# A change to a kernel

A Trainium2 kernel in raw Bass. Each change is traced through the code before it is run; then its result is given, and at the end why.

## The inputs

From the reference program:

~~~python
D_MODEL = 1024
BATCH = 1
SEQ = 512
DEPTH = 1
HEAD_DIM = 64
FOX_HEADS = 8
NSA_HEADS = 8
NSA_KV_HEADS = 2
CMP_BLOCK = 32
CMP_STRIDE = 16
CMP_HIDDEN = 256
SLC_BLOCK = 64
SLC_TOPK = 16
WINDOW = 512
Q_BLOCK = 128
N_GROUPS = 4
EXPERTS_PER_GROUP = 4
N_EXPERTS = N_GROUPS * EXPERTS_PER_GROUP
TOP_K_IN_GROUP = 2
D_EXPERT = 512
RMS_EPS = 1e-6
NEG_INF = -1e30
FORCE_SCORE = 1e4
FOX_W = FOX_HEADS * HEAD_DIM
NSA_W = NSA_HEADS * HEAD_DIM
NSA_KV_W = NSA_KV_HEADS * HEAD_DIM
IN_COLS = (FOX_W, FOX_W, FOX_W, FOX_HEADS,
           NSA_W, NSA_KV_W, NSA_KV_W, NSA_KV_W, NSA_KV_W, NSA_KV_W, NSA_KV_W, 3 * NSA_HEADS,
           D_MODEL, D_MODEL)
D_IN = sum(IN_COLS)
GRID_W = 64
EPS = 1e-6
NEG_INF_2 = -1e30
NA_HEADS = 8
NA_HEAD_DIM = 64
NA_WIN_H = 8
NA_WIN_W = 16
NA_QBLOCK_W = 16
NA_BAND_W = NA_QBLOCK_W + NA_WIN_W
NA_WIDTH = NA_HEADS * NA_HEAD_DIM
MLA_HEADS = 8
MLA_QK_NOPE = 64
MLA_QK_ROPE = 32
MLA_V_DIM = 64
MLA_Q_LORA = 256
MLA_KV_LORA = 128
MLA_QBLOCK = 128
def setup_inputs(seed=0):
    out = dict(first_inputs(seed))
    for name, value in second_inputs(seed + 1).items():
        if name != "x":
            out[name + "_2"] = value
    return out
def setup_inputs(seed=0):
    import zlib
    import numpy as np
    out = dict(_drawn_inputs(seed))
    spreads = {}
    factors = {'fox_q_g': 8.0,
     'fox_k_g': 4.316,
     'nsa_q_g': 8.0,
     'nsa_k_g': 7.517,
     'cmp_k_pos': 2.889,
     'b_group': 2.86,
     'b_router': 8.0,
     'mla_q_norm_g_2': 2.893,
     'ffn2_post_g_2': 3.368}
    for name, (base, spread) in spreads.items():
        noise = np.random.default_rng([zlib.crc32(name.encode()), seed]).standard_normal(out[name].shape)
        drawn = base * np.exp(spread * noise) if base else spread * noise
        out[name] = __import__('jax').numpy.asarray(drawn.astype(out[name].dtype))
    for name, factor in factors.items():
        out[name] = (out[name] * factor).astype(out[name].dtype)
    return out
~~~

## The kernel

This version passes the check below. Parts that the changes do not touch are left out, as marked.

~~~python
import numpy as np
P = 128
T, D = 512, 1024
NT = T // P
KD = D // P
H, DH = 8, 64
NE, NG, EPG, FE = 16, 4, 4, 512
NSLOT_BLOCKS = (2 * T + NE * (P - 1)) // P
F = 2816
NF = F // P
NCMP = 31
NEG = -1e30
# ... lines 13 to 158 left out
def build_blocks(nc, w, out):
# ... lines 160 to 178 left out
    X_AT, H_AT, G_AT, RAW_AT, HT_AT, A_AT = 0, 4096, 8192, 10240, 22528, 30720
# ... lines 180 to 207 left out
    xres, hn, gain = whole(X_AT, NT, D), whole(H_AT, NT, D), whole(G_AT + D, D)
# ... lines 209 to 252 left out
    Xb, Yb, rt = carve(0, D), carve(6144, D), carve(15360, 2048)
    Yt = [carve(7168, 2 * D), carve(9216, 2 * D), whole(HT_AT, 2 * D), whole(HT_AT + 2 * D, 2 * D)]
# ... lines 255 to 283 left out
    o2_part = carve(4096, NT, D)
    psum = nc.alloc_psum_tensor("psum", [P, 8, 512], f32)
    ps = [psum[:, i, :] for i in range(8)]
    Xn = nc.dram_tensor("x_normed", (T, D), f32, kind="Internal").ap()
    Ya = nc.dram_tensor("y_assigned", (2 * T, D), f32, kind="Internal").ap()
    Rp = nc.dram_tensor("rpb_padded", (H * 15, 64), f32, kind="Internal").ap()
    names = """rows_in0 rows_in1 rows_in2 rows_in3 early0 early1 early2 early3 ident_in const_in col_in0 cols_late moe0 moe1 moe2 moe3 moe4 moe5 moe6 moe7 moe8 moe9 moe10 moe11
# ... lines 291 to 341 left out
    def unit_in(u):
        return (s[f"early{u}"], 32) if u < EARLY else (raw_in[u % RAW], 32 * ((u - EARLY) // RAW + 1))
# ... lines 344 to 383 left out
    def make_phase(name):
# ... lines 385 to 389 left out
        for pair in range(len(heads) // 2):
# ... lines 391 to 395 left out
            for br in branches:
# ... lines 397 to 400 left out
                for i in range(NT):
                    for e_, h in enumerate(both):
                        st = dict(u=u, g=2 * pair + e_, e=e_, first=i == 0, last=i == NT - 1, mask=False, gate=None,
                                  table=None, shift=0, scale=-1.0, rows=P, dst=P * i, rot=None, j0=2 * (pair % 2) if kind == "na" else 0,
# ... lines 405 to 415 left out
                        elif br == "cmp":
                            st.update(lhsT=half(nqT, h)[:, h // 2, P * i:P * i + P], rhs=half(kcT, h)[:, kv, :], keys=NCMP,
                                      blocks=[(0, NCMP)], rows=NCMP, table=c_("cmp_dist"), shift=NCMP * i,
# ... lines 419 to 481 left out
    def attend_pe(pe, ph, table=None, fill=None):
# ... lines 483 to 487 left out
        for d in range(rounds + LAG):
# ... lines 489 to 518 left out
            for m in range(2 * (d - LAG), 2 * (d - LAG) + 2):
                if 0 <= m:
# ... lines 521 to 525 left out
                    for j, (c0, rows) in enumerate(st["blocks"]):
                        mm = nc.tensor.transpose(bank[0:rows, P * j:P * j + P], pbuf[:, c0:c0 + rows], ident)
# ... lines 528 to 591 left out
    def attend_act(act, ph, evac, table=None, fill=None, split=None):
# ... lines 593 to 597 left out
        for d in range(rounds + LAG):
# ... lines 599 to 603 left out
            for m in range(2 * (d - LAG), 2 * (d - LAG) + 2):
                if 0 <= m:
# ... lines 606 to 610 left out
                    nj, rows = len(st["blocks"]), st["rows"]
                    src = ps[2 + st["e"]][0:rows, 0:P * nj].rearrange("p (j q) -> p j q", j=nj)
                    nc.scalar.activation(PT[0:rows, st["e"], st["j0"]:st["j0"] + nj, st["dst"]:st["dst"] + P], src, ACT.Copy)\
# ... lines 614 to 670 left out
    with block, nc.allow_non_contiguous_dma(reason="gains of heads and outputs, a column each"):
        @block.sync
        def _(sp):
# ... lines 674 to 688 left out
            for t in range(NT):
                sp.dma_start(xres[:, t, :], w["x"][0, t * P:(t + 1) * P, :]).then_inc(s[f"rows_in{t}"], 16)
                if t == 1:
                    feed(0)
            sp.wait_ge(s["rows_in3"], 16)
            feed(1)
            sp.dma_start(const[:, P:masks], w["consts"][:, P:masks]).then_inc(s["const_in"], 16)
            for u in range(2, AT_MIX):
                feed(u)
            for u in range(AT_MIX, AT_OUT + 2):
                feed(u)
            sp.wait_ge(s["pt_psum"], len(first["steps"]))
            for t in range(NT):
                sp.dma_start(xres[:, t, :], w["x"][0, t * P:(t + 1) * P, :]).then_inc(s[f"rows_in{t}"], 16)
            for u in range(AT_OUT + 2, AT_FFN1):
                feed(u)
            sp.wait_ge(s["gate_scaled"], 16)
            sp.dma_start(const[:, masks:NCONST], w["consts"][:, masks:NCONST]).then_inc(s["const_in"], 16)
            def expert_unit(b, i, e):
                n, slot, _ = moe_unit(b, i)
                name, h = (("w_gate", i) if i < 2 else ("w_up", i - 2) if i < 4 else ("w_down", i - 4))
                if isinstance(n, int) and n >= 12 and b < STATIC:
                    sp.wait_ge(s["moe_lo"], 2 * (n - 11))
                elif not isinstance(n, int):
                    sp.wait_ge(s["moe_lo"], 2 * (n - 5))
                if isinstance(e, int):
                    src = w[name][0][e, :, :].rearrange("(p c) f -> p c f", p=P)
                else:
                    src = w[name][0][ds(e, 1), :, :].rearrange("o (p c) f -> p (o c) f", p=P)
                c = src.shape[1] // 2
                sp.dma_start(moe_raw[slot].rearrange("p (c f) -> p c f", c=c), src[:, c * h:c * h + c, :])\
                    .then_inc(moe_in[slot], 16)
            for i in range(4):
                if i == 0:
                    sp.wait_ge(s["pv_psum"], len(first["units"]))
                if i == 3:
                    sp.wait_ge(s["mixed"], 16)
                expert_unit(0, i, 0)
            for b in range(1, STATIC):
                for i in range(6):
                    n = moe_unit(b, i)[0]
                    if n in (4, 5):
                        sp.wait_ge(s["split_lo"], AT_OUT + n - 1)
                    if n == 6:
                        for t in range(NT):
                            sp.wait_ge(s["hn_ready"], t + 1)
                            sp.dma_start(Xn[t * P:(t + 1) * P, :], hn[:, t, :]).then_inc(s["xn_out"], 16)
                        sp.wait_ge(s["route_psum"], 1)
                    if n == 10:
                        sp.wait_ge(s["xn_out"], 16 * NT)
                    expert_unit(b, i, b if i < 4 else b - 1)
            sp.wait_ge(s["routed"], 1)
            last = last_block(sp)
            def expert(b):
                return sp.value_load(isml[0:1, ds(b - STATIC + 51, 1)], min_val=0, max_val=NE - 1)
            with sp.Fori(STATIC, last + 1) as b:
                e = expert(b)
                for i in range(4):
                    expert_unit(b, i, e)
                before = expert(b - 1)
                for i in range(4, 6):
                    expert_unit(b, i, before)
            final = expert(last)
            for i in range(2):
                n, slot, _ = moe_unit(last + 1, i)
                sp.wait_ge(s["moe_lo"], 12 * last + 2 * i)
                src = w["w_down"][0][ds(final, 1), :, :].rearrange("o (p c) f -> p (o c) f", p=P)
                sp.dma_start(moe_raw[slot].rearrange("p (c f) -> p c f", c=2), src[:, 2 * i:2 * i + 2, :])\
                    .then_inc(moe_in[slot], 16)
            def ffn_half(g, name, at, behind=None):
                gu, first_chunk, u0 = w[name + "_w_gu_2"][0], HALF * g, at + UNITS * g
                def gate_up_unit(v, i):
                    u = u0 + v
                    sp.wait_ge(s["split_lo"], i + (u - RAW + 1))
                    for k in range(2):
                        src = gu[:, ds(i * P + ((first_chunk + v) * P + k * F), P)].rearrange("(c p) n -> p c n", p=P)
                        sp.dma_start(piece(u, 1024 * k, src), src).then_inc(raw_in[u % RAW], 16)
                for v in range(3):
                    if v == RAW and behind:
                        behind()
                    feed(u0 + v)
                with sp.Fori(0, 2) as i:
                    for q in range(4):
                        gate_up_unit(3 + q, 4 * i)
                for v in range(HALF, UNITS):
                    feed(u0 + v)
            sp.wait_ge(s["moe_lo"], 156)
# ... lines 776 to 783 stand in the diff
                feed(u)
                if u == AT_MID + 9:
                    for r in range(4):
                        if r % 2 == 0:
                            sp.wait_ge(s["z2_evac"], 6 + r)
                        for b, band in enumerate((0, 8, 24, 32)):
                            src = v2[64 * (r % 2) + band:64 * (r % 2) + band + 32, :, :]
                            sp.dma_start(Vband[32 * r:32 * r + 32, b, :].rearrange("p (j n) -> p j n", j=2),
                                         src[:, r // 2:r // 2 + 3:2, :]).then_inc(s["band_in"], 16)
                    sp.wait_ge(s["z2_psum"], 16)
                    sp.dma_start(rope_t, w["consts"][:, NCONST + NLIST:NCONST + NLIST + T]).then_inc(s["const_in"], 16)
            ffn_half(0, "ffn2", AT_FFN2)
            ffn_half(1, "ffn2", AT_FFN2)
            for t in range(NT - 1):
                sp.wait_ge(s["res_ready"], 4 * 4 + t + 1)
                sp.dma_start(out[0, t * P:(t + 1) * P, :], xres[:, t, :]).then_inc(s["out_dma"], 16)
            for h in range(2):
                sp.wait_ge(s["res_ready"], 4 * 4 + NT + h)
                sp.dma_start(out[0, (NT - 1) * P:NT * P, 512 * h:512 * h + 512], xres[:, NT - 1, 512 * h:512 * h + 512])\
                    .then_inc(s["out_dma"], 16)
            sp.wait_ge(s["out_dma"], 16 * (NT + 1))
        @block.gpsimd
        def _(pool):
            steps_done = counter()
            def chained(ins):
                steps_done[0] += 1
                ins.then_inc(s["pool_step"], 1)
                pool.wait_ge(s["pool_step"], steps_done[0])
            gains = ["norm_ffn_g", "ffn1_post_g_2", "mix_post_g_2", "ffn2_post_g_2"]
            def load_gain(k):
                if k:
                    pool.wait_ge(s["gain_used"], k)
                pool.dma_start(gain, w[gains[k]].partition_broadcast(P)[:, 0, :]).then_inc(s["gain_in"], 16)
            def gain_column(k, name, sem):
                pool.dma_start(gain_col[k], w[name].rearrange("a (c p) -> p (a c)", p=P)).then_inc(s[sem], 16)
            def premultiplied(n):
                pool.wait_ge(s["gain_in"], 16 * (n + 1))
                pool.wait_ge(s["sumsq"], 4 * (1 + 2 * n) + 2)
                nc.gpsimd.tensor_tensor(hn[:, 0, :], hn[:, 0, :], gain, ALU.mult).then_inc(s["premul_pool"], 1)
            gain_column(0, "norm_mix_g", "col_in0")
            pool.wait_ge(s["rows_in3"], 16)
            pool.wait_ge(s["early0"], 32)
            for k, name in enumerate(("fox_q_g", "fox_k_g", "nsa_q_g", "nsa_k_g")):
                for a in (0, 64):
                    pool.dma_start(gcol[a:a + 64, k:k + 1], w[name].rearrange("a d -> d a")).then_inc(s["head_gain_in"], 16)
            for k, name in enumerate(("cmp_k_pos", "cmp_v_pos")):
                pool.dma_start(pos_raw[16 * k:16 * k + 16, :], w[name][0].rearrange("(c two) d -> c (two d)", two=2))\
                    .then_inc(s["pos_in"], 16)
            pool.dma_start(forget, w["b_forget"].partition_broadcast(P)[:, 0, :]).then_inc(s["misc_in"], 16)
            pool.dma_start(small[:, 526:526 + 4], w["b_group"].partition_broadcast(P)[:, 0, :]).then_inc(s["misc_in"], 16)
            pool.dma_start(small[:, 530:530 + 16], w["b_router"].partition_broadcast(P)[:, 0, :]).then_inc(s["misc_in"], 16)
            for k, name in enumerate(("cmp_k_w2", "cmp_v_w2")):
                pool.dma_start(cmp_w2[:, k, :, :], w[name][0].rearrange("(c p) d -> p c d", p=P)).then_inc(s["misc_in"], 16)
            pool.dma_start(small[:, 600:856], w["mla_q_norm_g_2"].partition_broadcast(P)[:, 0, :]).then_inc(s["misc_in"], 16)
            pool.dma_start(small[:, 856:984], w["mla_kv_norm_g_2"].partition_broadcast(P)[:, 0, :]).then_inc(s["misc_in"], 16)
            for k, name in ((2, "ffn1_pre_g_2"), (3, "mix_pre_g_2"), (4, "ffn2_pre_g_2")):
                gain_column(k, name, "cols_late")
            for k, name in enumerate(("na_out_norm_g_2", "mla_out_norm_g_2")):
                pool.dma_start(small[:, 984 + 4 * k:988 + 4 * k], w[name].rearrange("a (c p) -> p (a c)", p=P))\
                    .then_inc(s["misc_in"], 16)
            pool.dma_start(w_route[:, :, 0:4], w["w_group"][0].rearrange("(c p) n -> p c n", p=P)).then_inc(s["route_in"], 16)
            pool.dma_start(w_route[:, :, 4:20], w["w_router"][0].rearrange("(c p) n -> p c n", p=P))\
                .then_inc(s["route_in"], 16)
            for g, last in enumerate((4, 8, 16, 24)):
                pool.wait_ge(s["z_evac"], last)
                if g:
                    pool.wait_ge(s["sq_used"], g)
                if g < 3:
                    nc.gpsimd.tensor_tensor(sq, zs[g], zs[g], ALU.mult).then_inc(s["sq_done"], 1)
                else:
                    chained(nc.gpsimd.tensor_tensor(sq[:, :, 0:P], zc[:, :, 256:384], zc[:, :, 256:384], ALU.mult))
                    nc.gpsimd.tensor_tensor(sq[:, :, P:2 * P], zd[:, :, 0:P], zd[:, :, 0:P], ALU.mult)\
                        .then_inc(s["sq_done"], 1)
            attend_pool(pool, first)
            pool.wait_ge(s["mixed"], 16)
            load_gain(0)
            pool.dma_start(listc, w["consts"][:, NCONST:NCONST + NLIST]).then_inc(s["list_in"], 16)
            x_bound, y_bound = pool.to_reg(T - 1), pool.to_reg(2 * T - 1)
            def gather(index):
                pool.indirect_dma_start(Xb, None, Xn[:, :], bass.IndirectOffsetOnAxis(ap=index, axis=0),
                                        bounds_check=x_bound, oob_is_err=False).then_inc(s["x_slot"], 16)
            def scatter(index):
                pool.indirect_dma_start(Ya[:, :], bass.IndirectOffsetOnAxis(ap=index, axis=0), Yb, None,
                                        bounds_check=y_bound, oob_is_err=False).then_inc(s["y_out"], 16)
            def column(now, b):
                nc.gpsimd.tensor_tensor(now, isml[:, ds(b, 1)], isml[:, 49:50], ALU.add).then_inc(s["columns"], 1)
            def pause(k):
                nc.gpsimd.tensor_tensor(sums[:, k:k + 1], sums[:, 2:3], sums[:, 2:3], ALU.mult).then_inc(s["columns"], 1)
            pool.wait_ge(s["listed"], 2)
            pool.wait_ge(s["xn_out"], 16 * NT)
            gather(x_list[:, 0:1])
            for b in range(STATIC):
                pool.wait_ge(s["xtr_psum"], 2 * b + 2)
                gather(x_list[:, b + 1:b + 2])
                if b > 1:
                    pool.wait_ge(s["yb_high"], b - 1)
                    scatter(y_list[:, b - 2:b - 1])
            pool.wait_ge(s["routed"], 1)
            last = last_block(pool)
            nc.gpsimd.memset(isml[:, 49:50], 0).then_inc(s["columns"], 4 * STATIC)
            pool.wait_ge(s["columns"], 4 * STATIC)
            with pool.Fori(STATIC, last + 1) as b:
                pool.wait_ge(s["y_out"], 16 * b - 32)
                column(y_now, b - 2)
                pool.wait_ge(s["xtr_psum"], 2 * b + 2)
                column(x_now, b + (NB1 + 1))
                pool.wait_ge(s["columns"], 4 * b + 2)
                pause(0)
                gather(x_now)
                pool.wait_ge(s["yb_high"], b - 1)
                pause(1)
                scatter(y_now)
            column(isml[:, 48:49], last - 1)
            pool.wait_ge(s["x_slot"], 16 * last + 32)
            column(x_now, last)
            pool.wait_ge(s["columns"], 4 * last + 6)
            pause(3)
            pool.wait_ge(s["yb_high"], last)
            pause(4)
            scatter(isml[:, 48:49])
# ... lines 904 to 909 stand in the diff
            pool.dma_start(rpbs[0:120, 16:47], w["na_rpb_2"][0].rearrange("h a b -> (h a) b")).then_inc(s["rpb_moved"], 16)
            pool.wait_ge(s["rpb_moved"], 16)
            pool.dma_start(Rp, rpbs[0:120, :]).then_inc(s["rpb_moved"], 16)
            pool.wait_ge(s["rpb_moved"], 32)
            for h in range(H):
                for r in range(8):
                    src = bass.AP(tensor=Rp.tensor, offset=Rp.offset + 64 * (15 * h + r), ap=[[1, 16], [64, 8], [1, 48]])
                    pool.dma_start(xrev[16 * r:16 * r + 16, h, :].rearrange("p (j u) -> p j u", j=8), src)\
                        .then_inc(s["xrev_in"], 16)
            def add_squares(k, pairs):
                pool.wait_ge(s["o_sq"], pairs)
                nc.gpsimd.tensor_tensor(sq_sum[k], sq_sum[k], sq_new[k], ALU.add).then_inc(s["sq_added"], 1)
            def between(m):
                if m == 24:
                    pool.wait_ge(s["tab_psum"], 2 * H)
                    nc.gpsimd.memset(zero_tab, 0.0).then_inc(s["mla_tab"], 1)
                if m == 40:
                    pool.wait_ge(s["pt_psum"], second["n0"] + 2 * MLA_AT)
                    load_gain(2)
                if m in (26, 30, 54, 62):
                    add_squares(m // 32, 2 + 4 * (m // 32) + (m % 32 == 30))
            attend_pool(pool, second, between)
            premultiplied(2)
            load_gain(3)
        @block.tensor
        def _(pe):
            def keep_busy(bank, n, cols=512):
                for _ in range(n):
                    nc.tensor.matmul(bank[:, 512 - cols:512], ident, upper[:, 0:cols], start=True, stop=True)
            def raw_features(k, ready, between=0):
                for t in range(NT):
                    if t:
                        keep_busy(ps[KD - 1], between, P)
                    ready(t)
                    for c in range(KD):
                        mm = nc.tensor.transpose(ps[c][:, P * t:P * t + P], xres[:, t, P * c:P * c + P], ident)
                        if t == NT - 1:
                            mm.then_inc(s["ht_psum"], 1)
            def row_factor(k, bank):
                pe.wait_ge(s["diag_ready"], LATE.index(k) + 1)
                nc.tensor.matmul(bank, upper[:, 768:896], row_of[k], start=True, stop=True).then_inc(s["row_psum"], 1)
            def to_features(k, ready=None):
                for t in range(NT):
                    pe.wait_ge(s["hn_ready"], t + 1)
                    for half_ in range(2):
                        for c in range(4):
                            mm = nc.tensor.transpose(ps[2 * t + half_][:, P * c:P * c + P],
                                                     hn[:, t, P * (4 * half_ + c):P * (4 * half_ + c) + P], ident)
                        mm.then_inc(s["ht_psum"], 1)
            pe.wait_ge(s["ident_in"], 16)
            raw_features(0, lambda t: pe.wait_ge(s[f"rows_in{t}"], 16))
            def project(n, cols):
                for h in range(2):
                    u = 2 * n + h
                    pe.wait_ge(s["split_lo"], u + 1)
                    for t in range(NT):
                        j = 4 * n + t
                        if h == 0 and j >= 4:
                            pe.wait_ge(s["z_evac"], j - 3)
                        for c in range(4):
                            k = 4 * h + c
                            if n == 0 and t == 0:
                                pe.wait_ge(s["hT_low_ready"], k + 1)
                            mm = products(ps[j % 4][:, 0:cols], hT_hi[:, k, P * t:P * t + P], hT_lo[:, k, P * t:P * t + P],
                                          *weights(u, cols * c, cols), k == 0, k == KD - 1)
                        if h:
                            mm.then_inc(s["z_psum"], 1)
                    if h == 0:
                        mm.then_inc(s["unit_done"], 1)
                    if n == 0 and h:
                        pe.wait_ge(s["pos_in"], 32)
                        nc.tensor.transpose(ps[7][:, 0:32], pos_raw, ident[0:32, 0:32]).then_inc(s["pos_psum"], 1)
                        pe.wait_ge(s["const_in"], 16)
                        row_factor(0, ps[6])
                    if n == 5 and h == 0:
                        pe.wait_ge(s["z_evac"], 20)
                        heads_to_features(zc, [("tr_evac", 8 + p_ + 1) for p_ in range(2)])
            def heads_to_features(src, free):
                for p_, (sem, value) in enumerate(free):
                    pe.wait_ge(s[sem], value)
# ... lines 990 to 1456 left out
        def _(act):
# ... lines 1458 to 1505 left out
            def post_squares(evacuated):
                warm()
                for t in range(NT):
                    act.wait_ge(s["f_evac"], evacuated(t))
                    nc.scalar.activation(arena[:, t * D:t * D + D], hn[:, t, :], ACT.Square, accum_out=ss[:, t:t + 1])\
                        .then_inc(s["sumsq"], 1)
                root(rstd[:, 0:NT])
            def tail_squares(evacuated):
                def square(t, a, b, dst):
                    at = TAIL + (0, 1, 0, 2)[t] * D
                    return nc.scalar.activation(arena[:, at + a:at + b], hn[:, t, a:b], ACT.Square, accum_out=dst)
                warm()
                for t in range(NT - 1):
                    act.wait_ge(s["f_evac"], evacuated + 2 * t + 2)
                    square(t, 0, D, ss[:, t:t + 1]).then_inc(s["sumsq"], 1)
# ... lines 1521 to 1524 left out
                square(NT - 1, 512, D, ss[:, NT - 1:NT]).then_inc(s["sumsq"], 1)
# ... lines 1526 to 1758 left out
        def _(dve):
# ... lines 1760 to 1773 left out
            def row_rstd():
                norms[0] += 1
                dve.wait_ge(s["sumsq"], summed())
                variance(rstd[:, 0:NT], ss[:, 0:NT], D).then_inc(s["var_ready"], 1)
# ... lines 1778 to 1788 left out
            def late_root(k):
                norms[0] += 1
                dve.wait_ge(s["sumsq"], summed())
                variance(late[k], ss[:, 0:NT], D).then_inc(s["var_ready"], 1)
# ... lines 1793 to 1804 left out
            def post_norm(factor, done=()):
# ... lines 1806 to 1810 left out
                V.tensor_scalar(rstd[:, 0:NT], ss[:, 0:NT], f2 / D, f2 * 1e-6, ALU.mult, ALU.add).then_inc(s["var_ready"], 1)
# ... lines 1812 to 1820 left out
            def tail(g):
                n, f2, before = tails[0] + 1, 4.0, summed()
                gained_rows = arena[:, TAIL + 3 * D:TAIL + 4 * D]
# ... lines 1824 to 1829 left out
                def row_variance(t):
                    dve.wait_ge(s["sumsq"], before + (t + 1 if t < NT - 1 else NT + 1))
                    if t < NT - 1:
                        ins = V.tensor_scalar(rstd[:, t:t + 1], ss[:, t:t + 1], f2 / D, f2 * 1e-6, ALU.mult, ALU.add)
                    else:
                        ins = V.scalar_tensor_tensor(out=rstd[:, t:t + 1], in0=ss[:, t:t + 1], scalar=f2 / D, in1=ss[:, 30:31],
# ... lines 1836 to 1843 left out
                def finish(t):
                    inverse_root(rstd[:, t:t + 1])
                    dve.wait_ge(s["premul"], 7 * (n - 1) + t + 1)
                    add_rows(t, 0, D).then_inc(s["res_ready"], 1)
# ... lines 1848 to 1858 left out
                chained(V.tensor_scalar(ss[:, 30:31], ss[:, 31:32], f2 / D, f2 * 1e-6, ALU.mult, ALU.add))
# ... lines 1860 to 1862 left out
                for a, b in ((0, D),) if g == 1 else ((0, 512), (512, D)):
# ... lines 1864 to 2056 left out
            for t in range(NT):
                dve.wait_ge(s[f"rows_in{t}"], 32)
# ... lines 2059 to 2112 left out
                chained(V.scalar_tensor_tensor(out=nov, in0=count, scalar=float(P * k), in1=nov, op0=ALU.is_gt, op1=ALU.add))
            tri = rt[:, 512:768].rearrange("p (a b) -> p a b", a=16)
            chained(V.tensor_tensor(tri, c_("tri16").rearrange("p (a b) -> p a b", a=16),
                                    view(nov, [[0, 16], [1, 16]]), ALU.mult))
            chained(V.tensor_reduce(off, tri, AX.X, ALU.add))
            chained(V.tensor_tensor(over, off, nov, ALU.subtract))
            chained(V.scalar_tensor_tensor(out=over, in0=over, scalar=float(P), in1=c_("over_of"), op0=ALU.mult, op1=ALU.add))
            dve.wait_ge(s["route_psum"], 3)
            slot, beyond = rt[:, 800:864], rt[:, 944:1008]
            rank, by_tok = ps[1][:, 0:64].rearrange("p (t e) -> p t e", t=R), "p (t e) -> p t e"
            chained(V.scalar_tensor_tensor(out=beyond.rearrange(by_tok, t=R), in0=rank, scalar=float(P),
                                           in1=view(over, [[0, R], [1, 16]]), op0=ALU.is_gt, op1=ALU.mult))
            chained(V.tensor_tensor(slot.rearrange(by_tok, t=R), rank, view(c_("slot_of"), [[0, R], [1, 16]]), ALU.add))
            chained(V.tensor_tensor(slot, slot, beyond, ALU.add))
            pos = rt[:, 864:872]
            for k in range(2):
                chained(V.tensor_tensor(rt[:, 880:944], slot, M[k], ALU.mult))
                chained(V.tensor_reduce(pos[:, 4 * k:4 * k + 4], rt[:, 880:944].rearrange("p (t e) -> p t e", t=R), AX.X, ALU.add))
            dve.wait_ge(s["list_in"], 16)
            reached = rt[:, 1280:1280 + 8 * NB1].rearrange("p (j b) -> p j b", j=8)
            blocks, low_row = rt[:, 1488:1496], rt[:, 1496:1504]
            def per_block(name):
                return view(l_(name), [[0, 8], [1, LISTS[name][1]]])
            def of_assigned(ap, n):
                return ap.unsqueeze(2).to_broadcast([P, 8, n])
            chained(V.tensor_tensor(reached, of_assigned(pos, NB1), per_block("bound"), ALU.is_ge))
            chained(V.tensor_reduce(blocks, reached, AX.X, ALU.add))
            chained(V.scalar_tensor_tensor(out=low_row, in0=blocks, scalar=-float(P), in1=pos, op0=ALU.mult, op1=ALU.add))
            V.tensor_tensor(in_row.rearrange("p (j n) -> p j n", j=8), of_assigned(low_row, P), per_block("row"), ALU.is_equal)\
                .then_inc(s["spread"], 1)
            chained(V.tensor_tensor(reached, of_assigned(blocks, NB1), per_block("block"), ALU.is_equal))
            V.tensor_tensor(reached, reached, of_assigned(l_("assigned"), NB1), ALU.mult).then_inc(s["spread"], 1)
            unused, entry = rt[:, 1504:1504 + NB1], ps[7][:, 0:NB1]
            dve.wait_ge(s["route_psum"], 4)
            chained(V.tensor_scalar(unused, entry, 0.0, float(1 << 21), ALU.is_equal, ALU.mult))
            V.scalar_tensor_tensor(out=y_list, in0=entry, scalar=-1.0, in1=unused, op0=ALU.add, op1=ALU.add).then_inc(s["listed"], 1)
            dve.wait_ge(s["listed"], 1)
            V.tensor_scalar(x_list, y_list, 1, None, ALU.arith_shift_right).then_inc(s["listed"], 1)
            for i in range(2):
                moe_low(0, i)
            cmp_ = rt[:, 1152:1280].rearrange("p (b e) -> p b e", b=8)
            chained(V.tensor_tensor(cmp_, view(off, [[0, 8], [1, 16]]),
                                    c_("iota_block").unsqueeze(2).to_broadcast([P, 8, 16]), ALU.is_le))
            eb = rt[:, 1600:1610]
            chained(V.tensor_reduce(eb[:, 2:10], cmp_, AX.X, ALU.add))
            chained(V.tensor_scalar(eb[:, 2:10], eb[:, 2:10], float(NE - 1), None, ALU.min))
            for k in range(2):
                chained(V.memset(eb[:, k:k + 1], float(STATIC - 1 + k)))
            V.tensor_scalar(isml[:, 60:61], off[:, 15:16], float(STATIC), None, ALU.add)
            V.tensor_copy(isml[:, 50:60], eb).then_inc(s["routed"], 1)
            def slot_low(b):
                for h_ in range(2):
                    part = XT_lo[:, 4 * h_:4 * h_ + 4, :], XT_hi[:, 4 * h_:4 * h_ + 4, :]
                    dve.wait_ge(s["xt_ready"], 2 * b + (h_ + 1))
                    V.tensor_tensor(part[0], ps[2 + h_].rearrange("p (c q) -> p c q", c=4), part[1].bitcast(f32), ALU.subtract)\
                        .then_inc(s["xt_low"], 1)
            def expert_round(b):
                zero = isinstance(b, int) and b == 0
                n0 = moe_unit(b, 0)[0]
                for i in (2, 3):
                    moe_low(b, i)
                if not zero:
                    moe_low(b, 4)
                dve.wait_ge(s["silu_done"], b + 1)
                dve.wait_ge(s["moe_done"], 2 * n0 + 8)
                V.tensor_tensor(hb, ps[1], sg, ALU.mult).then_inc(s["hb_ready"], 1)
                if not zero:
                    moe_low(b, 5)
                slot_low(b + 1)
                for i in (4, 5) if zero else (6, 7):
                    moe_low(b, i)
                dve.wait_ge(s["hts_ready"], b + 1)
                V.tensor_tensor(HT_lo, ps[6].rearrange("p (c q) -> p c q", c=4), HT_hi.bitcast(f32), ALU.subtract)\
                    .then_inc(s["hts_low"], 1)
            slot_low(0)
            for b in range(STATIC):
                expert_round(b)
            last = last_block(dve)
            with dve.Fori(STATIC, last + 1) as b:
                expert_round(b)
# ... lines 2193 to 2200 stand in the diff
                    if k == 0:
                        chained(ins)
                ins.then_inc(s["res_ready"], 1)
            raw_low(2)
            late_root(2)
            def ffn_half(g):
                base = HALF * g
                u0 = (AT_FFN1, AT_FFN1 + UNITS, AT_FFN2, AT_FFN2 + UNITS)[g]
                def chunk(v, i=0):
                    if isinstance(v, int) and v == 0 and g % 2 == 0:
                        dve.wait_ge(s["row_ready"], (2, 4)[g // 2])
                    unit_through(dve, u0 + v, i)
                    V.tensor_tensor(sgb[:, v % 2, :], ps[2 * (v % 2)], row_of[(2, 4)[g // 2]], ALU.mult).then_inc(s["ff_scaled"], 1)
                    dve.wait_ge(s["ff_silu"], i + (base + v + 1))
                    V.tensor_tensor(sgb[:, v % 2, :], ps[2 * (v % 2) + 1], sgb[:, v % 2, :], ALU.mult).then_inc(s["gated"], 1)
                    dve.wait_ge(s["hid_high"], i + (base + v + 1))
                    lo, hi = (a[:, v, :] if isinstance(i, int) else a[:, ds(i + v, 1), :].rearrange("p a q -> p (a q)")
                              for a in (hid_lo, hid_hi))
                    V.tensor_tensor(lo, sgb[:, v % 2, :], hi.bitcast(f32), ALU.subtract).then_inc(s["ff_hid"], 1)
                    split_low(u0 + v + 2, i)
                for v in range(3):
                    chunk(v)
                with dve.Fori(0, 2) as i:
                    for q in range(4):
                        chunk(3 + q, 4 * i)
                for v in range(HALF + 2, UNITS):
                    split_low(u0 + v)
                if g % 2 == 0:
                    split_low(u0 + UNITS)
                    split_low(u0 + UNITS + 1)
                else:
                    tail(g)
            ffn_half(0)
            ffn_half(1)
            split_low(AT_MID)
            raw_low(3)
            split_low(AT_MID + 1)
            late_root(3)
            def na_table(g):
                dve.wait_ge(s["tab_psum"], H + g + 1)
                free_tab(dve, second, g)
                src = ps[TABLE_BANK[g]][:, 0:384].rearrange("p (j u) -> p j u", j=8)
                for v, off_ in enumerate((0, 8, 16)):
                    ins = V.tensor_tensor(tab2[g % 4][:, 256 * v:256 * v + 256].rearrange("p (j c) -> p j c", j=8),
                                          src[:, :, 16 - off_:48 - off_],
                                          c_("na_mask")[:, 256 * v:256 * v + 256].rearrange("p (j c) -> p j c", j=8), ALU.add)
                ins.then_inc(s["na_tab"], 1)
            for n in range(2):
                split_low(AT_MID + 2 * n + 2)
                if n == 0:
                    dve.wait_ge(s["row_ready"], 3)
                else:
                    dve.wait_ge(s["const_in"], 32)
                    for g in range(3):
                        na_table(g)
                for r in range(4):
                    dve.wait_ge(s["z2_psum"], 4 * n + r + 1)
                    if n:
                        ins = V.scalar_tensor_tensor(out=kT2[:, r, :], in0=ps[4 + r], scalar=0.125, in1=row_of[3],
                                                     op0=ALU.mult, op1=ALU.mult)
                    else:
                        src, rows = (a.rearrange("p (r b c) -> p r b c", r=8, b=4) for a in (ps[r], row_of[3]))
                        ins = V.tensor_tensor(qT2[:, r, :].rearrange("p (b r c) -> p r b c", b=4, r=8), src, rows, ALU.mult)
                    ins.then_inc(s["z2_first"], 1)
                if n == 0:
                    split_low(AT_MID + 3)
            def rope(x1, x2, cos, sin):
                t1, t2, t3, t4 = (ropes[:, k, :].rearrange("p (t f) -> p t f", t=NT) for k in range(4))
                V.tensor_tensor(t1, x1, cos, ALU.mult)
                V.tensor_tensor(t2, x2, sin, ALU.mult)
                V.tensor_tensor(t3, x2, cos, ALU.mult)
                chained(V.tensor_tensor(t4, x1, sin, ALU.mult))
                V.tensor_tensor(x1, t1, t2, ALU.subtract)
                chained(V.tensor_tensor(x2, t3, t4, ALU.add))
            def second_opening(d):
                for c in {9: (0, 1), 10: (2,)}.get(d, ()):
                    dve.wait_ge(s["ct_ready"], c + 1)
                    V.tensor_tensor(cT_lo[:, c, :], ps[6 + c % 2], cT_hi[:, c, :].bitcast(f32), ALU.subtract).then_inc(s["ct_low"], 1)
                for j in mla_jobs(d - 1):
                    kind, p = MLA_JOBS[j]
# ... lines 2281 to 2362 left out
def kernel(**inputs):
# ... lines 2364 to 2375 left out
    out = nc.dram_tensor("out_0", (1, T, D), _mybir.dt.float32, kind="ExternalOutput").ap()
# ... lines 2377 to 2379 left out
~~~

## The check

Each version is built for the chip and then run in the instruction-level simulator with its race detector on. The run must end, and the outputs must be finite and agree with the reference within bounds. A version can fail by a data race, a semaphore race, a deadlock, NaN or inf, wrong values, a read of memory that it has not written, or a refusal by the build. The simulator fills memory that was never written with NaN and refuses most reads of bytes that still belong to an earlier tile. The race detector takes semaphore waits and drains, with what follows from them, as order. Queue order serves between TensorE's matmuls and transposes, except in the row-tile case below; on another engine it does not order a compute instruction's write after an earlier compute instruction's read, whatever the distance. It also counts as data races, when nothing orders them, two engines on one PSUM bank and 32-partition quadrant, reads included; two matmuls from different row tiles of one tiling mode into one bank and quadrant; and two Pool instructions in which different Q7 cores both read or both write the same 16 partitions, the cores being counted from each operand's start partition. A wait on an engine's compute instruction covers its earlier compute instructions. Most reads of SBUF or PSUM bytes last written under another tensor's name are refused, padding included.

## Change 1, to the kernel above

~~~diff
--- before.py
+++ after.py
@@ -776,8 +776,10 @@
             def load_assigned():
                 sp.wait_ge(s["y_out"], 16 * last + 16)
                 for t in range(NT):
-                    sp.dma_start(Yt[t], Ya[2 * P * t:2 * P * t + 2 * P, :].rearrange("(p k) d -> p (k d)", k=2))\
-                        .then_inc(s[f"rows_in{t}"], 16)
+                    rows = Ya[2 * P * t:2 * P * t + 2 * P, :].rearrange("(p k) d -> p k d", k=2)
+                    for k in range(2):
+                        arrived = s[f"early{t}"] if k else s[f"rows_in{t}"]
+                        sp.dma_start(Yt[t][:, D * k:D * k + D], rows[:, k, :]).then_inc(arrived, 16)
             ffn_half(0, "ffn1", AT_FFN1, load_assigned)
             ffn_half(1, "ffn1", AT_FFN1)
             for u in range(AT_MID, AT_FFN2):
@@ -904,6 +906,7 @@
             pool.wait_ge(s["yb_high"], last + 1)
             pause(5)
             scatter(x_now)
+            pool.wait_ge(s["early3"], 48)
             load_gain(1)
             pool.wait_ge(s["fd_psum"], 16)
             chained(nc.gpsimd.memset(rpbs[0:120, :], 0.0))
@@ -2193,8 +2196,8 @@
             split_low(AT_FFN1)
             split_low(AT_FFN1 + 1)
             for t in range(NT):
-                dve.wait_ge(s[f"rows_in{t}"], 48)
                 for k in range(2):
+                    dve.wait_ge(s[f"early{t}"] if k else s[f"rows_in{t}"], 48)
                     ins = V.scalar_tensor_tensor(out=xres[:, t, :], in0=Yt[t][:, D * k:D * k + D],
                                                  scalar=wts[:, 4 * k + t:4 * k + t + 1], in1=xres[:, t, :],
                                                  op0=ALU.mult, op1=ALU.add)
~~~

### Trace

1. The hunks, in order.
 - SP, `load_assigned`: one DMA per `t` of [128, 2048] on `rows_in{t}` becomes two of [128, 1024]. Half k=0 goes on `rows_in{t}` and half k=1 on `early{t}`.
 - Pool: `pool.wait_ge(s["early3"], 48)` is added between `scatter(x_now)` and `load_gain(1)`.
 - DVE: the single wait on `rows_in{t}` at 48 becomes a wait per `k`, with `early{t}` for k=1.

2. Do the new access patterns move the same bytes? The old source viewed `(p k) d` as `p (k d)`, so partition p held row 2p in columns 0..1023 and row 2p+1 in columns 1024..2047. The new one takes `rows[:, k, :]`, which is row 2p+k, into `Yt[t][:, D * k:D * k + D]`. For t=0, k=1, p=0 that is Ya row 1 into columns 1024..2047. For t=3, k=1, p=127 it is row 768+255=1023, the last of `2 * T` rows. Both sides are [128, 1024] with a contiguous last dimension and partitions in dim 0, and SP does a plain fp32 copy. The union per `t` is the old footprint, and the two halves are disjoint.

3. Is `Ya` complete before either half reads it? `sp.wait_ge(s["y_out"], 16 * last + 16)` stands before the whole loop. Scatters number one per block 0..last: the static trips b=2..STATIC-1, the dynamic loop's b-2, then `isml[:, 48:49]` for last-1 and `x_now` for last. That makes last+1 scatters and 16·last+16. The eight loads follow the full count, so the source is settled.

4. What is the count on `early{t}`? `unit_in` returns `(s[f"early{u}"], 32)` for u < EARLY, and the names run from early0 to early3, matching NT=4. Units give 32 and the new DMA makes 48. `rows_in{t}` goes 16, 32, 48 as before, from the first x load, the second x load and half k=0. The helper `feed` and other users of `early` are left out; the printed expectation of 32 fits 48 exactly.

5. Could the third increment on `early{t}` meet an old wait at 32? It is issued only after `y_out`, that is after Pool's last scatters, themselves behind `yb_high` of the last block. Pool's own `early0` wait at 32 is far earlier in its program. The input waits of the splitting engines precede projection, attention, routing and the expert outputs that feed `yb_high`. Conversely, 48 cannot be reached without the late DMA: earlier additions stop at 32. Each in-flight load among the eight has its own semaphore, so no partial counts of two DMAs are mixed, the hazard the Trainium skill's DMA page warns of. No ambiguous wait arises from the printed lines.

6. Does DVE read each half only when it has landed? For t=0, k=0: wait `rows_in0` ≥ 48, then read `Yt[0][:, 0:1024]`, update `xres`, and `chained(ins)` closes the read-after-write on `xres`. For k=1: wait `early0` ≥ 48, then read columns 1024..2047 and increment `res_ready`. t=2 uses `rows_in2` and `early2`; t=3 uses `rows_in3` and `early3`. The conditional expression picks the same semaphore for the same `k` as SP does. Each DMA contributes the full 16, so the data is visible, and `res_ready` still follows both halves for any later overwrite of `Yt`.

7. Can Pool's added wait close a cycle? Pool has issued every scatter before it, so SP's `y_out` wait does not need Pool beyond that line. SP must also pass `moe_lo` 156 and the first feeds of `ffn_half(0, ...)`. `behind()` runs at `v == RAW` within range(3), before `feed(u0 + v)` of that trip. Those feeds wait on `split_lo` of older units, made by DVE without the second gain. DVE's `split_low(AT_FFN1)` and `split_low(AT_FFN1 + 1)` need units fed before `load_assigned`, provided RAW is 2; its definition is left out. Nothing printed before the load needs `gain_in` 32. Pool is released once SP's last load lands.

8. Does the wait hide a need to cover other loads? Completion on SP's queue is not FIFO. `load_gain(1)` writes `gain`, at `whole(G_AT + D, D)`, and first waits `gain_used` ≥ 1. The previous text had no wait on any `Yt` load here, so the line only adds order. The definition of `carve` is left out, but the footprints of `Yt` and `gain` and their other waits are unchanged. The later memset of `rpbs` still sits behind `fd_psum` ≥ 16.

9. Weighing: no fault was found. The riskiest new access is DVE's read of the k=1 half, closed by `dve.wait_ge(s[f"early{t}"] ..., 48)` against SP's matching increment. The remaining doubt is an unseen user of `early`. The forecast is that the version passes.

Verdict before the run: it passes the check (chance of passing: 88 in 100).

### Result

The version passed the check.

## Why change 1 passed

A near version failed with a semaphore race:

~~~text
SemaphoreRace: DVE (I-14967) waits for semaphore $100 rows_in0 >= 48, which can be met by SP (I-486) (incremented it to 48) and also by SP (I-487) (incremented it to 64): on hardware the wait may pass after either.
~~~

From that version to this one:

~~~diff
--- before.py
+++ after.py
@@ -779,5 +779,6 @@
                     rows = Ya[2 * P * t:2 * P * t + 2 * P, :].rearrange("(p k) d -> p k d", k=2)
                     for k in range(2):
-                        sp.dma_start(Yt[t][:, D * k:D * k + D], rows[:, k, :]).then_inc(s[f"rows_in{t}"], 16)
+                        arrived = s[f"early{t}"] if k else s[f"rows_in{t}"]
+                        sp.dma_start(Yt[t][:, D * k:D * k + D], rows[:, k, :]).then_inc(arrived, 16)
             ffn_half(0, "ffn1", AT_FFN1, load_assigned)
             ffn_half(1, "ffn1", AT_FFN1)
@@ -906,5 +907,5 @@
             pause(5)
             scatter(x_now)
-            pool.wait_ge(s["rows_in3"], 64)
+            pool.wait_ge(s["early3"], 48)
             load_gain(1)
             pool.wait_ge(s["fd_psum"], 16)
@@ -2197,5 +2198,5 @@
             for t in range(NT):
                 for k in range(2):
-                    dve.wait_ge(s[f"rows_in{t}"], 48 + 16 * k)
+                    dve.wait_ge(s[f"early{t}"] if k else s[f"rows_in{t}"], 48)
                     ins = V.scalar_tensor_tensor(out=xres[:, t, :], in0=Yt[t][:, D * k:D * k + D],
                                                  scalar=wts[:, 4 * k + t:4 * k + t + 1], in1=xres[:, t, :],
~~~

The likeliest place to break was the count that tells DVE which half of `Yt[t]` has landed. The near version put both halves on `rows_in{t}` and had DVE wait `48 + 16 * k`. Its run stopped because `rows_in0 >= 48` could be met by SP I-486 (to 48) or by I-487 (to 64). Nothing made SP hold back the second DMA until DVE had passed the first wait or the first DMA had completed.

The rule comes from the message: a wait must not be one that different increments can meet, unless the increment it does not count is ordered after the wait or after the increments it counts. The Trainium skill's DMA page gives the chip's reason. Up to 16 engines finish independently, so with two DMAs in flight on one semaphore the later one's early completions can fill the earlier one's count, and the wait can pass over stale data.

Here `arrived = s[f"early{t}"] if k else s[f"rows_in{t}"]` gives each of the eight DMAs its own semaphore among those in flight. DVE's wait uses the same choice at 48. Both names fit: `rows_in{t}` had 32 from two x loads, and `unit_in` puts a unit's full count on `early{t}` at 32. The reuse comes after `sp.wait_ge(s["y_out"], 16 * last + 16)`, far behind the old waits.

The trace in hindsight. The forecast was right. Step 5 decided it: one semaphore for each load in flight, and 48 unreachable before the late DMA. Step 6 matched each DVE wait to its DMA. Step 4 and step 5 rested on `feed` and other users of `early`, which are left out; step 7 rested on `feed` and on RAW being 2; step 8 on `carve`. The simulator pass settles, for the checker, the doubts over an unseen user of `early` and over a cycle through the added Pool wait. The chip was not run.

To carry over. When one DMA is split into several that are in flight together, check that each part waited for separately has its own semaphore, and that a reused semaphore's earlier total is complete or its earlier waits are finished before the new increment.
